# A change to a kernel

A Trainium2 kernel in Tile for eight cores. Each change is traced through the code before it is run; then its result is given, and at the end why.

## The inputs

From the reference program:

~~~python
D_MODEL = 1024
BATCH = 1
SEQ = 512
DEPTH = 1
N_META = 16
CHUNK = 64
PAD = CHUNK - N_META
M_HEADS = 4
R_HEADS = 4
HEAD_DIM = D_MODEL // (M_HEADS + R_HEADS)
M_WIDTH = M_HEADS * HEAD_DIM
R_WIDTH = R_HEADS * HEAD_DIM
MIX_WIDTH = M_WIDTH + R_WIDTH
PROJ_WIDTH = 4 * M_WIDTH + 4 * R_WIDTH + 2 * M_HEADS
PEER_HEADS = 8
PEER_KEYS = 128
PEER_EXPERTS = PEER_KEYS * PEER_KEYS
PEER_TOPK = 16
PEER_QDIM = 256
PEER_TOKEN_BLOCK = 256
ROPE_BASE = 10000.0
EPS = 1e-6
kernel_name = "hymba_mlstm_retnet_peer_block"
F32 = jnp.float32
_drawn_inputs = setup_float32
def setup_float32(seed: int = 0) -> dict:
    key = jax.random.key(0)
    ks = jax.random.split(key, 16)
    nrm = jax.random.normal
    x = nrm(ks[0], (BATCH, SEQ, D_MODEL), F32)
    meta_tokens = nrm(ks[1], (N_META, D_MODEL), F32)
    norm1_w = 1.0 + 0.01 * nrm(ks[2], (DEPTH, D_MODEL), F32)
    w_in = nrm(ks[3], (DEPTH, D_MODEL, PROJ_WIDTH), F32) * D_MODEL ** -0.5
    i_bias = 0.1 * nrm(ks[4], (DEPTH, M_HEADS), F32)
    f_bias = jnp.linspace(3.0, 6.0, M_HEADS, dtype=F32)[None, :] + 0.01 * nrm(ks[5], (DEPTH, M_HEADS), F32)
    gate_bias = jnp.concatenate([i_bias, f_bias], axis=-1)
    m_norm_w = 1.0 + 0.01 * nrm(ks[6], (DEPTH, M_WIDTH), F32)
    r_norm_w = 1.0 + 0.01 * nrm(ks[7], (DEPTH, R_WIDTH), F32)
    w_out = nrm(ks[8], (DEPTH, MIX_WIDTH, D_MODEL), F32) * MIX_WIDTH ** -0.5
    norm2_w = 1.0 + 0.01 * nrm(ks[9], (DEPTH, D_MODEL), F32)
    peer_w_query = nrm(ks[10], (DEPTH, D_MODEL, PEER_HEADS * PEER_QDIM), F32) * D_MODEL ** -0.5
    peer_sub_keys = nrm(ks[11], (DEPTH, 2, PEER_KEYS, PEER_QDIM // 2), F32) * (PEER_QDIM // 2) ** -0.5
    peer_w_down = nrm(ks[12], (DEPTH, PEER_EXPERTS, D_MODEL), F32) * D_MODEL ** -0.5
    peer_w_up = nrm(ks[13], (DEPTH, PEER_EXPERTS, D_MODEL), F32) * PEER_HEADS ** -0.5
    final_norm_w = 1.0 + 0.01 * nrm(ks[14], (D_MODEL,), F32)
    return {"x": x, "meta_tokens": meta_tokens, "norm1_w": norm1_w, "w_in": w_in,
            "gate_bias": gate_bias, "m_norm_w": m_norm_w, "r_norm_w": r_norm_w, "w_out": w_out,
            "norm2_w": norm2_w, "peer_w_query": peer_w_query, "peer_sub_keys": peer_sub_keys,
            "peer_w_down": peer_w_down, "peer_w_up": peer_w_up, "final_norm_w": final_norm_w}
def setup_float32(seed=0):
    import zlib
    import numpy as np
    out = dict(_drawn_inputs(seed))
    spreads = {}
    factors = {'m_norm_w': 23.843, 'r_norm_w': 41.726, 'norm2_w': 21.29, 'final_norm_w': 33.123}
    for name, (base, spread) in spreads.items():
        noise = np.random.default_rng([zlib.crc32(name.encode()), seed]).standard_normal(out[name].shape)
        drawn = base * np.exp(spread * noise) if base else spread * noise
        out[name] = __import__('jax').numpy.asarray(drawn.astype(out[name].dtype))
    for name, factor in factors.items():
        out[name] = (out[name] * factor).astype(out[name].dtype)
    return out
def setup_inputs():
    return {k: jnp.asarray(v).astype(jnp.bfloat16) for k, v in setup_float32(0).items()}
~~~

## The kernel

This version passes the check below. Parts that the changes do not touch are left out, as marked.

~~~python
import contextlib
import numpy as np
from concourse import mybir
import concourse.bass as bass
F32 = mybir.dt.float32
BF = mybir.dt.bfloat16
FH = mybir.dt.float16
U32 = mybir.dt.uint32
I32 = mybir.dt.int32
ALU = mybir.AluOpType
AF = mybir.ActivationFunctionType
AX = mybir.AxisListType
# ... lines 13 to 21 left out
def bc(ap, axis, n):
    shape = list(ap.shape)
    shape[axis] = n
    return ap.broadcast_to(shape)
def _cand_segments():
    segs, off = [], 0
    for k1 in range(8):
        n = 16 // (k1 + 1)
        segs.append((off, k1, n))
        off += n
    return segs, off, off + 8
def _tables():
# ... lines 34 to 38 left out
    rope = np.zeros((2, 128, 2, 528), np.float16)
    rope[0, :, 0] = 1.0
    rope[1, :, 0] = cs
    rope[1, :, 1] = sn
    core = np.zeros((8, 128, 16), np.float32)
# ... lines 44 to 52 left out
    code = np.zeros(ncand, np.int32)
    for off, k1, n in segs:
        code[off:off + n] = k1 * 16 + np.arange(n)
    code[o8:o8 + 8] = (np.arange(8) + 8) * 16
    return rope, core, np.ascontiguousarray(np.broadcast_to(code[None, :], (128, ncand)))
def kernel(tc, ins, outs):
    nc = tc.nc
    out = outs[0]
    V, S, G, T = nc.vector, nc.scalar, nc.gpsimd, nc.tensor
    segs, o8, NC = _cand_segments()
    rope_np, core_np, code_np = _tables()
    d_rope = nc.inline_tensor(rope_np, name="rope_tab")
    d_core = nc.inline_tensor(core_np, name="core_tab")
    d_code = nc.inline_tensor(code_np, name="code_tab")
    pid = nc.sync.partition_id()
    m4 = pid & 4
    mix = m4 >> 2
    hd = pid & 3
# ... lines 71 to 80 stand in the diff
    def after(inst, other):
# ... lines 82 to 87 stand in the diff
        cst["cc"] = cst["cm"].__enter__()
        cst["n"] = 0
    def closed():
        cst["cm"].__exit__(None, None, None)
    def a2a(dst, src, pat, form):
        cc = cst["cc"]
        r = cc.sems[cst["n"]]
        cst["n"] += 1
        inc = cc.remote_dma_broadcast_einops(dst, src, remote_sem=r, **{form: pat})
        cc.wait_inc(r, inc, acquire=[dst])
    wdT = P0.tile([128, 8, 2048], BF, name="wdT")
    wu = P0.tile([128, 16, 1024], BF, name="wu")
    xall = [P0.tile([128, 8, 8, 32], FH, name="xall%d" % i) for i in range(2)]
    ysend = [P0.tile([128, 8, 32], FH, name="ysend%d" % i) for i in range(2)]
    yrecv = [P0.tile([128, 8, 32], FH, name="yrecv%d" % i) for i in range(2)]
    act = P0.tile([128, 2, 16, 256], BF, name="act")
    q16 = P0.tile([128, 2, 2, 256], FH, name="q16")
    wq = P0.tile([128, 8, 256], BF, name="wq")
    keysT = P0.tile([128, 1, 256], BF, name="keysT")
    coreT = P0.tile([128, 16], F32, name="coreT")
    ident32 = P0.tile([128, 128], F32, name="ident32")
    tri32 = P0.tile([128, 128], F32, name="tri32")
    ones32 = P0.tile([128, 128], F32, name="ones32")
    nmask = P0.tile([128, 128], F32, name="nmask")
    ident16 = P0.tile([128, 128], FH, name="ident16")
    perm16 = P0.tile([128, 128], FH, name="perm16")
    identb = P0.tile([128, 128], BF, name="identb")
    iok = P0.tile([128, 16, 16], FH, name="iok")
    ion = P0.tile([128, 128], I32, name="ion")
    code = P0.tile([128, NC], I32, name="code")
    h2 = [P0.tile([128, 8, 32], F32, name="h2_%d" % i) for i in range(2)]
    wrow = P0.tile([24, 128], BF, name="wrow")
    wvf = P0.tile([128, 3, 8], F32, name="wvf")
    onesb = P0.tile([128, 128], BF, name="onesb")
    isM = coreT[:, 0:1]
    isR = coreT[:, 1:2]
    V.memset(onesb[:], 1.0)
    epst = P0.tile([128, 1], F32, name="epst")
    V.memset(epst[:], EPS)
    V.memset(ones32[:], 1.0)
    G.affine_select(ident32[:], ones32[:], [[-1, 128]], ALU.is_equal, 0.0, base=0, channel_multiplier=1)
    G.affine_select(tri32[:], ones32[:], [[1, 128]], ALU.is_ge, 0.0, base=0, channel_multiplier=-1)
    G.tensor_scalar(nmask[:], tri32[:], -1.0e4, 1.0e4, ALU.mult, ALU.add)
    G.tensor_copy(ident16[:], ident32[:])
    G.tensor_copy(identb[:], ident32[:])
    G.tensor_copy(perm16[:, 0:64], ident32[:, 64:128])
    G.tensor_copy(perm16[:, 64:128], ident32[:, 0:64])
    warm = P0.tile([128, 512], BF, name="warm")
    V.memset(warm[:], 0.0)
    wbk = wps.tile([128, 512], F32, name="wbk")
    def heat(n, w=None, m=None):
        w = warm[:, 0:128] if w is None else w
        m = warm[:] if m is None else m
        for _ in range(n):
            hm = T.matmul(wbk[:, 0:m.shape[-1]], w, m, start=True, stop=True)
        return hm
    heat(24)
    P1 = tc.alloc_tile_pool(name="mixer", bufs=1)
    wo = P1.tile([128, 8, 1024], BF, name="wo")
    xmine = P1.tile([32, 2, 1024], BF, name="xmine")
    xT = P1.tile([128, 8, 528], BF, name="xT")
    w1 = P1.tile([128, 8], BF, name="w1")
    wg = P1.tile([128, 8, 8], BF, name="wg")
    wsrc = ins["w_in"][0].rearrange("(k p) c -> p k c", p=128)
    wbase = m4 * 512 + hd * 128
    nc.sync.dma_start_transpose(out=xT[:, :, 0:16], in_=ins["meta_tokens"][:, :])
    nc.sync.dma_start_transpose(out=xT[:, :, 16:528], in_=ins["x"][0])
    gb = P1.tile([128, 8], BF, name="gb")
    nc.scalar.dma_start(out=w1[:], in_=ins["norm1_w"][0].rearrange("(k p) -> p k", p=128))
    nc.scalar.dma_start(out=gb[:], in_=bc(ins["gate_bias"][0:1, :], 0, 128))
    nc.scalar.dma_start(out=wg[:], in_=wsrc[:, :, 4096:4104])
    wosrc = ins["w_out"][0].rearrange("(h p) d -> p h d", p=128)
    nc.scalar.dma_start(out=wo[:, :, 0:256], in_=wosrc[:, :, 0:256])
    S.preload_act_table_set("natural_log_exp_and_others")
    win = P1.tile([128, 8, 514], BF, name="win")
    rope = P1.tile([128, 2, 528], FH, name="rope")
    def load_win(q):
        nc.sync.dma_start(out=win[:, :, 128 * q:128 * q + 128], in_=wsrc[:, :, bass.ds(wbase + 512 * q, 128)])
    nc.sync.dma_start(out=coreT[:], in_=d_core[bass.ds(pid, 1), :, :].rearrange("o p f -> p (o f)"))
    load_win(0)
    load_win(1)
    nc.sync.dma_start(out=rope[:], in_=d_rope[bass.ds(mix, 1), :, :, :].rearrange("o p a f -> p (o a) f"))
    load_win(2)
    load_win(3)
    nw2 = P1.tile([128, 2, 128], BF, name="nw2")
# ... lines 173 to 190 stand in the diff
    for k in range(8):
        if k in (2, 6):
            G.tensor_tensor(sq[:, k, :], xT[:, k, :], xT[:, k, :], ALU.mult)
        else:
            S.activation(sq[:, k, :], xT[:, k, :], AF.Square)
        xo = V.tensor_scalar(xw[:, k, :], xT[:, k, :], wvf[:, 0, k:k + 1], None, ALU.mult)
    g4 = P1.tile([128, 8, 2, 4], F32, name="g4")
    g4o = V.tensor_tensor(g4[:], wg[:].rearrange("p k (a h) -> p k a h", a=2),
                    bc(bc(coreT[:, 8:12].unsqueeze(1).unsqueeze(1), 1, 8), 2, 2), ALU.mult)
    with nc.allow_low_precision(reason="selection of one bf16 weight"):
        V.tensor_reduce(win[:, :, 512:514], g4[:], AX.X, ALU.add)
    after(g4o, xo)
    gbs = P1.tile([128, 2, 4], F32, name="gbs")
    V.tensor_tensor(gbs[:], gb[:].rearrange("p (a h) -> p a h", a=2),
                    bc(coreT[:, 8:12].unsqueeze(1), 1, 2), ALU.mult)
    gbias = P1.tile([128, 2], F32, name="gbias")
    V.tensor_reduce(gbias[:], gbs[:], AX.X, ALU.add)
    for k in (0, 2):
        hmm = heat(3, m=xw[:, k, 0:512])
    G.iota(iok[:], [[1, 16], [0, 16]], base=0, channel_multiplier=0, allow_small_or_imprecise_dtypes=True)
    G.iota(ion[:], [[1, 128]], base=0, channel_multiplier=0)
    def tk(c):
        return (0, 16) if c == 0 else (16 + 128 * (c - 1), 128)
    ssb = bank([128, 18])
    ssum = P1.tile([128, 5], F32, name="ssum")
    V.memset(ssum[:], 1024.0)
    for c in range(5):
        o, n = tk(c)
        for k in range(8):
            smm = T.matmul(ssb[:n, c:c + 1], sq[:, k, o:o + n], onesb[:, 0:1], start=k == 0, stop=k == 7)
            if k == 0:
                after(smm, hmm)
# ... lines 223 to 225 left out
        return P1.tile([128, w], F32, name=name)
    lrs, rstd = sm("lrs"), sm("rstd")
    S.activation(lrs[:], ssum[:], AF.Ln, scale=1.0 / 1024, bias=epst[:])
    S.activation(rstd[:], lrs[:], AF.Exp, scale=-0.5)
    qT = P1.tile([128, 512], FH, name="qT")
    kT = P1.tile([128, 528], FH, name="kT")
    qr = P1.tile([128, 512], FH, name="qr")
    kr = P1.tile([128, 528], FH, name="kr")
    qb = bank([128, 512])
    for k in range(8):
        qmm = T.matmul(qb[:], win[:, k, 0:128], xw[:, k, 16:528], start=k == 0, stop=k == 7)
        if k == 0:
            after(qmm, smm)
    graw = P1.tile([128, 5, 2], F32, name="graw")
    V.memset(graw[:], 0.0)
    for c in range(5):
        o, n = tk(c)
        for k in range(8):
            gmm = T.matmul(ssb[:n, 8 + 2 * c:10 + 2 * c], xw[:, k, o:o + n], win[:, k, 512:514], start=k == 0, stop=k == 7)
            if k == 0:
                after(gmm, qmm)
    V.tensor_copy(graw[:, 1:5, :], ssb[:, 10:18].rearrange("p (c a) -> p c a", a=2))
    V.tensor_copy(graw[:16, 0, :], ssb[:16, 8:10])
    kmb = bank([128, 16])
    for k in range(8):
        kmm = T.matmul(kmb[:], win[:, k, 128:256], xw[:, k, 0:16], start=k == 0, stop=k == 7)
        if k == 0:
            after(kmm, gmm)
    kb = bank([128, 512])
    for k in range(8):
        T.matmul(kb[:], win[:, k, 128:256], xw[:, k, 16:528], start=k == 0, stop=k == 7)
    zeros = P1.tile([128, 128], F32, name="zeros")
    G.memset(zeros[:], 0.0)
    gi, ff, e1, lf, lfm = sm("gi"), sm("ff"), sm("e1"), sm("lf"), sm("lfm")
    pre, FF, u = sm("pre"), sm("FF"), sm("u")
    V.tensor_tensor(ff[:], graw[:, :, 1], rstd[:], ALU.mult)
    V.tensor_scalar(ff[:], ff[:], gbias[:, 1:2], None, ALU.add)
    V.tensor_single_scalar(e1[:], ff[:], -80.0, ALU.max)
    S.activation(e1[:], e1[:], AF.Exp, scale=-1.0)
    e1ln = S.activation(e1[:], e1[:], AF.Ln, bias=1.0)
    V.tensor_tensor(gi[:], graw[:, :, 0], rstd[:], ALU.mult)
    V.tensor_scalar(gi[:], gi[:], gbias[:, 0:1], isM, ALU.add, ALU.mult)
    V.scalar_tensor_tensor(lf[:], e1[:], -1.0, ff[:], ALU.mult, ALU.min)
    V.scalar_tensor_tensor(lf[:], lf[:], isM, coreT[:, 2:7], ALU.mult, ALU.add)
    V.memset(lfm[:], 0.0)
    V.tensor_copy(lfm[:16, 0:1], lf[:16, 0:1])
    V.tensor_copy(lfm[:, 1:5], lf[:, 1:5])
    V.tensor_tensor_scan(pre[:], lfm[:], zeros[:, 0:5], 0.0, ALU.add, ALU.add)
    V.tensor_tensor(pre[:], pre[:], lfm[:], ALU.subtract)
    fb = bank([128, 8])
    T.matmul(fb[:, 0:5], tri32[:], lfm[:], start=True, stop=False)
    fmm = T.matmul(fb[:, 0:5], ones32[:], pre[:], start=False, stop=True)
    uu = V.tensor_tensor(u[:], gi[:], fb[:, 0:5], ALU.subtract)
    dg = P1.tile([128, 5, 128], F32, name="dg")
    Mb = P1.tile([128, 512], F32, name="Mb")
# ... lines 281 to 288 stand in the diff
            if c == 0:
                T.matmul(ubm[:], ones32[:16, :], dg[:16, 0, 0:16], start=True, stop=True)
                V.tensor_reduce(m0[:], ubm[:], AX.X, ALU.max)
                V.tensor_single_scalar(m0[:], m0[:], 0.0, ALU.max)
# ... lines 293 to 318 stand in the diff
                          reason="gate chain first")
    kmc = V.tensor_copy(kr[:, 0:16], kmb[:])
    after(kmc, uu)
    rotate(qT, qr, 0, 256, 16)
    rotate(kT, kr, 0, 16, 0)
    rotate(kT, kr, 16, 272, 0)
    vt = P1.tile([128, 5, 129], FH, name="vt")
    on = P1.tile([128, 4, 128], F32, name="on")
    th = P1.tile([128, 4, 128], F32, name="th")
# ... lines 328 to 342 stand in the diff
    post = P1.tile([128, 4, 128], F32, name="post")
    V.tensor_scalar(nwr[:], nw2[:, 1, :], isR, None, ALU.mult)
    V.tensor_scalar(nwb[:], nw2[:, 0, :], isM, None, ALU.mult)
    onw = P1.tile([128, 4, 128], F32, name="onw")
    mcol, emr = sm("mcol", 4), sm("emr", 4)
# ... lines 348 to 373 stand in the diff
    hh = P1.tile([128, 4, 128], F32, name="hh")
    den, dneg = sm("den", 4), sm("dneg", 4)
    bst = P1.tile([128, 4, 6], F32, name="bst")
    mv = P1.tile([128, 4, 2], F32, name="mv")
# ... lines 378 to 515 stand in the diff
            for k in range(8):
                mm(b[:], wq[:, k, 128 * p:128 * p + 128], xall[hf][:, :, k, :], start=k == 0, stop=k == 7)
            S.copy(q16[:, hf, p, :].rearrange("p (g r t) -> p r g t", g=2, r=8), b[:].rearrange("p r (g t) -> p r g t", g=2))
        fence()
    def down(hf, *es_):
        for e in es_:
            b = bank([128, 2, 256], tag="dn")
            for i in range(2):
                for k in range(8):
                    mm(b[:, i, :].rearrange("p (r f) -> p r f", r=8), wdT[:, k, 128 * (e + i):128 * (e + i) + 128],
                             xall[hf][:, :, k, :], start=k == 0, stop=k == 7)
# ... lines 527 to 541 stand in the diff
                mm(b[:, i, p, :], q16[:, hf, p, 128 * i:128 * i + 128], keysT[:, 0, 128 * p:128 * p + 128], start=True, stop=True)
        op = V.scalar_tensor_tensor(scp[:].rearrange("p t a n -> p (t a) n"),
                               b[:].rearrange("p t a n -> p (t a) n").bitcast(I32), -128,
# ... lines 545 to 550 stand in the diff
        scr = [rp.tile([128, 128], F32, name="scr%d" % i) for i in range(4)]
        for t in range(2):
            for p in range(2):
                vm_ = V.max(s16[:, t, p, 0:8], scf[:, t, p, :])
                if gate is not None and t + p == 2:
                    after(vm_, gate)
        for t in range(2):
            for p in range(2):
                V.match_replace(scr[2 * t + p][:], s16[:, t, p, 0:8], scf[:, t, p, :], -3.0e38)
        for t in range(2):
            for p in range(2):
                V.max(s16[:, t, p, 8:16], scr[2 * t + p][:])
        ii = rp.tile([128, 2, 2, 16], I32, name="ii")
        ih = rp.tile([128, 2, 2, 16], FH, name="ih")
        cand = rp.tile([128, 2, NC], F32, name="cand")
        for off, k1, n in segs:
            V.tensor_tensor(cand[:, :, off:off + n], bc(s16[:, :, 0, k1:k1 + 1], 2, n), s16[:, :, 1, 0:n], ALU.add)
        V.tensor_tensor(cand[:, :, o8:o8 + 8], s16[:, :, 0, 8:16], bc(s16[:, :, 1, 0:1], 2, 8), ALU.add)
        V.tensor_single_scalar(ii[:], s16[:].bitcast(I32), 127, ALU.bitwise_and)
        V.tensor_copy(ih[:], ii[:])
        ci = cand[:].bitcast(I32)
        V.scalar_tensor_tensor(ci, ci, -256, bc(code[:].unsqueeze(1), 1, 2), ALU.bitwise_and, ALU.bitwise_or)
        top = rp.tile([128, 2, 16], F32, name="top")
        scr2 = [rp.tile([128, NC], F32, name="scrb%d" % i) for i in range(2)]
# ... lines 575 to 580 left out
        kk = rp.tile([128, 2, 2, 16], I32, name="kk")
        kf = rp.tile([128, 2, 2, 16], FH, name="kf")
        ti = top[:].bitcast(I32)
# ... lines 584 to 586 left out
        ex = rp.tile([128, 2, 16], F32, name="ex")
        zz = rp.tile([128, 2], F32, name="zz")
        V.tensor_tensor(ex[:], top[:], bc(top[:, :, 0:1], 2, 16), ALU.subtract)
        xe = S.activation(ex[:], ex[:], AF.Exp)
        for o in behind:
            after(xe, o)
        trip = rp.tile([128, 3, 2, 16], FH, name="trip")
        eq = rp.tile([128, 2, 2, 16, 16], FH, name="eq")
        for a in range(2):
            V.tensor_tensor(eq[:, a], bc(kf[:, a].unsqueeze(2), 2, 16), bc(iok[:].unsqueeze(1), 1, 2), ALU.is_equal)
        for a in range(2):
            V.tensor_tensor(eq[:, a], eq[:, a], bc(ih[:, :, a, :].unsqueeze(3), 3, 16), ALU.mult)
        with nc.allow_low_precision(reason="sum of one nonzero small integer"):
            for a in range(2):
                V.tensor_reduce(trip[:, a], eq[:, a].rearrange("p t k s -> p t s k"), AX.X, ALU.add)
        V.tensor_reduce(zz[:], ex[:], AX.X, ALU.add)
        V.reciprocal(zz[:], zz[:])
        V.tensor_tensor(trip[:, 2], ex[:], bc(zz[:].unsqueeze(2), 2, 16), ALU.mult)
        return trip
    def rout_send(trip, hold=False):
        rsend = rp.tile([16, 8, 3, 32], FH, name="rsend")
        rrecv = rrecvs[0 if hold else 1]
        for a in range(3):
            b = bank([16, 2, 8, 16], FH)
            for t in range(2):
                tp(b[:, t].rearrange("p r f -> p (r f)"), trip[:, a, t, :], ident16[:])
            rs_ = S.copy(rsend[:, :, a, :].rearrange("p r (t f) -> p r t f", t=2), b[:].rearrange("p t r f -> p r t f"))
        fence()
        if hold:
            G.tensor_copy(rrecv[:, 0, 0:2], wdT[:, 0, 1024:2048:512])
            opened(4, rrecvs[0][:], rrecvs[1][:], grecv[:])
        a2a(rrecv[:], rsend[:], "R p S a f -> S (R p) a f", "rearrange")
        return rrecv, rs_
    def onehot(rrecv, g, gate=None):
        A = ohp.tile([128, 128, 16], FH, name="A")
        B = ohp.tile([128, 128, 16], FH, name="B")
        ts = slice(16 * g, 16 * g + 16)
        op = V.tensor_tensor(A[:], iot[:], bc(rrecv[:, 0, ts].unsqueeze(1), 1, 128), ALU.is_equal)
        V.tensor_tensor(B[:], iot[:], bc(rrecv[:, 1, ts].unsqueeze(1), 1, 128), ALU.is_equal)
        V.tensor_tensor(B[:], B[:], bc(rrecv[:, 2, ts].unsqueeze(1), 1, 128), ALU.mult)
        if gate is not None:
            after(op, gate)
        return A, B
    def gate_tile(hf, g, AB):
        gs2 = gsend[:, hf].rearrange("p s i t -> p (s i) t")
        A, B = AB
        for q in range(4):
            b = bank([128, 4, 128])
            for i in range(4):
                mm(b[:, i, :], B[:, :, 4 * q + i], A[:, :, 4 * q + i], start=True, stop=True)
            last = S.copy(gs2[:, :, 16 * g + 4 * q:16 * g + 4 * q + 4], b[:].rearrange("p t i -> p i t"))
        fence()
        return last
    def gate_send(hf):
        a2a(grecv[:, hf], gsend[:, hf], "R p S i f -> S p R i f", "rearrange")
    wusrc = ins["peer_w_up"][0].rearrange("(e p) d -> p e d", p=128)
    def load_wu(lo, hi, src):
        g = V.tensor_copy(wu[:, lo:hi, 0:1].rearrange("p a b -> p (a b)"), src)
        for i in range(lo, hi, 2):
            nc.sync.dma_start(out=wu[:, i:i + 2, :], in_=wusrc[:, i:i + 2, :])
        return g
# ... lines 648 to 663 stand in the diff
    g4_ = down(1, 2, 4)
# ... lines 665 to 671 stand in the diff
    gate_tile(0, 0, oh)
    oh = onehot(r0, 1)
# ... lines 674 to 680 stand in the diff
    oh = onehot(r1, 1)
    glu = down(1, 12, 14)
    glast = gate_tile(1, 1, oh)
    gate_send(1)
    closed()
    acc = P2.tile([128, 2, 8, 32], F32, name="acc")
    s2f = P2.tile([128, 2, 8, 32], BF, name="s2f")
    hwf = P2.tile([128, 2, 8, 32], F32, name="hwf")
    for hf in range(2):
        for e in range(16):
            a4 = act[:, hf, e].rearrange("p (r f) -> p r f", r=8)
            V.tensor_tensor(a4, a4, grecv[:, hf, :, e, :], ALU.mult)
    def up(hf, ds, tag="bk"):
        b = bank([128, len(ds), 256], tag=tag)
        fence()
        for i, d in enumerate(ds):
            for e in range(16):
                mm(b[:, i, :], wu[:, e, 128 * d:128 * d + 128], act[:, hf, e, :], start=e == 0, stop=e == 15)
        return b
    rcvs = {}
    for hf, d0, n in ((0, 0, 8), (1, 0, 4), (1, 4, 3), (1, 7, 1)):
        rcvs[hf, d0] = P2.tile([128, 8, n, 32], BF, name="rcv%d%d" % (hf, d0))
    def send(hf, d0, n, banks, behind=None):
        snd = P2.tile([128, 8, n, 32], BF, name="snd%d%d" % (hf, d0))
        rcv = rcvs[hf, d0]
        o = 0
        for b in banks:
            m = b.shape[1]
            cp = S.copy(snd[:, :, o:o + m, :], b[:].rearrange("p d (s f) -> p s d f", s=8))
            if behind is not None:
                after(cp, behind.pop(0))
                behind = behind or None
            o += m
        a2a(rcv[:], snd[:], "R p S d f -> S p R d f", "rearrange")
        return rcv
    def absorb(hf, d0, n, rcv):
        hs = slice(d0, d0 + n)
        V.tensor_reduce(acc[:, hf, hs], rcv[:].rearrange("p r d f -> p d f r"), AX.X, ALU.add)
        V.tensor_tensor(h2[hf][:, hs], h2[hf][:, hs], acc[:, hf, hs], ALU.add)
        sq_ = S.activation(s2f[:, hf, hs], h2[hf][:, hs], AF.Square)
        V.tensor_tensor(hwf[:, hf, hs], h2[hf][:, hs], bc(wvf[:, 2, hs].unsqueeze(2), 2, 32), ALU.mult)
        return sq_
    orecvs = [b[0:32].rearrange("p h s i t -> p (h s i t)").rearrange("p (r d) -> p r d", r=8) for b in (gsend, grecv)]
    def final(hf):
        osend = P2.tile([32, 1024], BF, name="osend%d" % hf)
# ... lines 726 to 768 left out
~~~

## The check

Each version is built for the chip and then run in the instruction-level simulator with its race detector on. The run must end, and the outputs must be finite and agree with the reference within bounds. A version can fail by a data race, a semaphore race, a deadlock, NaN or inf, wrong values, a read of memory that it has not written, or a refusal by the build. The simulator fills memory that was never written with NaN and refuses most reads of bytes that still belong to an earlier tile. Tile gives a tile its slot at its first write; tiles of one tag take their slots in the order in which the code first writes them, while other ready work may be reordered; a deadlock over slots is found when the kernel is built.

## Change 1, to the kernel above

~~~diff
--- before.py
+++ after.py
@@ -71,10 +71,15 @@
     es = contextlib.ExitStack()
     P0 = es.enter_context(tc.sbuf_pool(name="keep", bufs=1))
     wps = es.enter_context(tc.psum_pool(name="wps", bufs=1))
-    pst = contextlib.ExitStack()
-    ps = pst.enter_context(tc.psum_pool(name="ps", bufs=7))
-    pools = {"bk": ps}
-    def bank(shape, dt=F32, tag="bk"):
+    pools = {"bk": es.enter_context(tc.psum_pool(name="ps2", bufs=4)),
+             "dn": es.enter_context(tc.psum_pool(name="ps3", bufs=3))}
+    rot = {"n": 0}
+    def bank(shape, dt=F32, tag=None):
+        if tag is None:
+            tag = "bk"
+            if rot["n"] is not None:
+                tag = "bk" if rot["n"] % 7 < 4 else "dn"
+                rot["n"] += 1
         return pools[tag].tile(shape, dt, name=tag, tag=tag)
     def bcast(dst, src, rows=128):
         nc.sync.dma_start(out=dst, in_=src)
@@ -82,6 +87,22 @@
         tc.add_manual_dep(inst.ins, other.ins.name,
                           mybir.DependencyInfo(mybir.DependencyClass.NoSync, mybir.DependencyReason.DATA),
                           reason="issue order")
+    def seq(*insts):
+        for a, b in zip(insts, insts[1:]):
+            after(b, a)
+    st = {"cur": None, "prev": None}
+    def note(inst):
+        if st["prev"] is not None:
+            after(inst, st["prev"])
+            st["prev"] = None
+        st["cur"] = inst
+        return inst
+    def mm(*a, **k):
+        return note(T.matmul(*a, **k))
+    def tp(*a, **k):
+        return note(T.transpose(*a, **k))
+    def fence():
+        st["prev"] = st["cur"]
     cst = {}
     def opened(n, *bufs):
         cst["cm"] = tc.collective(replica_groups=RG, shared_outs=list(bufs), sems=n)
@@ -173,18 +194,17 @@
     nc.sync.dma_start(out=nw2[:, 0, :], in_=bc(ins["m_norm_w"][0:1, bass.ds(hd * 128, 128)], 0, 128))
     nc.sync.dma_start(out=nw2[:, 1, :], in_=bc(ins["r_norm_w"][0:1, bass.ds(hd * 128, 128)], 0, 128))
     for i in range(2):
+        nc.sync.dma_start(out=xmine[:, i, :], in_=ins["x"][0, bass.ds(pid * 32 + 256 * i, 32), :])
+    nc.sync.dma_start(out=wrow[8:16, :], in_=ins["norm2_w"][0].rearrange("(k p) -> k p", p=128))
+    nc.sync.dma_start(out=wrow[16:24, :], in_=ins["final_norm_w"].rearrange("(k p) -> k p", p=128))
+    nc.sync.dma_start(out=wrow[0:8, :], in_=ins["norm1_w"][0].rearrange("(k p) -> k p", p=128))
+    for i in range(2):
         nc.sync.dma_start_transpose(out=wdT[:, :, 512 * i:512 * i + 512],
                                     in_=ins["peer_w_down"][0, 512 * i:512 * i + 512, :])
     nc.sync.dma_start_transpose(out=keysT[:], in_=ins["peer_sub_keys"][0].rearrange("a n q -> (a n) q"))
     for i in range(1, 4):
         nc.sync.dma_start(out=wo[:, :, 256 * i:256 * i + 256], in_=wosrc[:, :, 256 * i:256 * i + 256])
-    for i in range(2):
-        nc.sync.dma_start(out=xmine[:, i, :], in_=ins["x"][0, bass.ds(pid * 32 + 256 * i, 32), :])
-    nc.sync.dma_start(out=wrow[8:16, :], in_=ins["norm2_w"][0].rearrange("(k p) -> k p", p=128))
-    nc.sync.dma_start(out=wrow[16:24, :], in_=ins["final_norm_w"].rearrange("(k p) -> k p", p=128))
-    nc.sync.dma_start(out=wrow[0:8, :], in_=ins["norm1_w"][0].rearrange("(k p) -> k p", p=128))
     nc.sync.dma_start(out=code[:], in_=d_code[:, :])
-    nc.sync.dma_start(out=wq[:], in_=ins["peer_w_query"][0].rearrange("(k p) c -> p k c", p=128))
     V.tensor_copy(wvf[:, 0, :], w1[:])
     xw = P1.tile([128, 8, 528], FH, name="xw")
     sq = P1.tile([128, 8, 528], BF, name="sq")
@@ -281,8 +301,9 @@
     m0 = sm("m0", 1)
     ubm = bank([128, 16])
     ub, lnr = sm("ub"), sm("lnr")
-    def running(c0, c1, behind=None):
+    def running(c0, c1):
         ubc = bank([128, 256])
+        sc_ = []
         for c in range(c0, c1):
             n = tk(c)[1]
             V.tensor_scalar(dg[:n, c, :n], ident32[:n, :n], u[:n, c:c + 1], None, ALU.mult)
@@ -293,26 +314,23 @@
             else:
                 lo = 128 * (c - 1)
                 bl = lo % 256
-                um = T.matmul(ubc[:, bl:bl + 128], ones32[:], dg[:, c, :], start=True, stop=True)
-                if behind is not None:
-                    after(um, behind)
-                V.tensor_tensor_scan(Mb[:, lo:lo + 128], ubc[:, bl:bl + 128], zeros[:],
-                                     m0[:, 0:1] if c == 1 else Mb[:, lo - 1:lo], ALU.max, ALU.max)
+                mm(ubc[:, bl:bl + 128], ones32[:], dg[:, c, :], start=True, stop=True)
+                sc_.append(V.tensor_tensor_scan(Mb[:, lo:lo + 128], ubc[:, bl:bl + 128], zeros[:],
+                                                m0[:, 0:1] if c == 1 else Mb[:, lo - 1:lo], ALU.max, ALU.max))
+        return sc_
     running(0, 3)
     V.tensor_copy(FF[:], fb[:, 0:5])
     V.tensor_scalar(lnr[:], lrs[:], -0.5, float(-0.5 * np.log(128.0)), ALU.mult, ALU.add)
     V.tensor_tensor(ub[:], u[:], lnr[:], ALU.add)
-    def rotate(dst, raw, lo, hi, off, behind=None):
+    def rotate(dst, raw, lo, hi, off):
         n = hi - lo
         b = bank([128, n])
-        rm = T.matmul(b[:], perm16[:], raw[:, lo:hi], start=True, stop=True)
-        if behind is not None:
-            after(rm, behind)
+        mm(b[:], perm16[:], raw[:, lo:hi], start=True, stop=True)
         t1 = P1.tile([128, n], FH, name="rt1_%d_%d" % (off, n))
         t2 = P1.tile([128, n], FH, name="rt2_%d_%d" % (off, n))
-        V.tensor_tensor(t2[:], b[:], rope[:, 1, off + lo:off + hi], ALU.mult)
+        v1 = V.tensor_tensor(t2[:], b[:], rope[:, 1, off + lo:off + hi], ALU.mult)
         (G if n > 16 else V).tensor_tensor(t1[:], raw[:, lo:hi], rope[:, 0, off + lo:off + hi], ALU.mult)
-        V.tensor_tensor(dst[:, lo:hi], t1[:], t2[:], ALU.add)
+        return v1, V.tensor_tensor(dst[:, lo:hi], t1[:], t2[:], ALU.add)
     for cp in (S.copy(qr[:], qb[:]), S.copy(kr[:, 16:528], kb[:])):
         tc.add_manual_dep(cp.ins, e1ln.ins.name,
                           mybir.DependencyInfo(mybir.DependencyClass.NoSync, mybir.DependencyReason.DATA),
@@ -328,15 +346,16 @@
     for c in range(5):
         G.tensor_copy(vt[:tk(c)[1], c, 128:129], isM[:tk(c)[1]])
     def values(c0, c1):
+        ons = []
         for c in range(c0, c1):
             o, n = tk(c)
             b = bank([128, 256])
             for k in range(8):
-                vm = T.matmul(b[:n, :], xw[:, k, o:o + n], win[:, k, 256:512], start=k == 0, stop=k == 7)
+                mm(b[:n, :], xw[:, k, o:o + n], win[:, k, 256:512], start=k == 0, stop=k == 7)
             S.activation(vt[:n, c, 0:128], b[:n, 0:128], AF.Copy, scale=rstd[:n, c:c + 1])
             if c > 0:
-                V.tensor_scalar(on[:, c - 1, :], b[:, 128:256], rstd[:, c:c + 1], -80.0, ALU.mult, ALU.max)
-        return vm
+                ons.append(V.tensor_scalar(on[:, c - 1, :], b[:, 128:256], rstd[:, c:c + 1], -80.0, ALU.mult, ALU.max))
+        return ons
     nwb = P1.tile([128, 128], F32, name="nwb")
     nwr = P1.tile([128, 128], F32, name="nwr")
     sg = P1.tile([128, 4, 128], F32, name="sg")
@@ -348,26 +367,29 @@
     V.scalar_tensor_tensor(mcol[:], lrs[:, 1:5], -0.5, FF[:, 1:5], ALU.mult, ALU.add)
     def sides(half):
         hs = slice(2 * half, 2 * half + 2)
-        S.activation(th[:, hs], on[:, hs], AF.Exp, scale=-1.0)
+        first = S.activation(th[:, hs], on[:, hs], AF.Exp, scale=-1.0)
         S.activation(th[:, hs], th[:, hs], AF.Ln, bias=1.0)
         S.activation(th[:, hs], th[:, hs], AF.Exp, scale=-1.0)
+        return first
     def mcols(half):
         hs = slice(2 * half, 2 * half + 2)
         mcb = bank([128, 2])
         for c in range(2):
             lo = 256 * half + 128 * c
-            T.matmul(mcb[:, c:c + 1], Mb[0:1, lo:lo + 128], ones32[0:1, 0:1], start=True, stop=True)
-        V.tensor_tensor(mcol[:, hs], mcol[:, hs], mcb[:], ALU.add)
+            mm(mcb[:, c:c + 1], Mb[0:1, lo:lo + 128], ones32[0:1, 0:1], start=True, stop=True)
+        mo = V.tensor_tensor(mcol[:, hs], mcol[:, hs], mcb[:], ALU.add)
         S.activation(emr[:, hs], mcol[:, hs], AF.Exp, scale=-1.0)
+        return mo
     def sides2(half):
         hs = slice(2 * half, 2 * half + 2)
         if half:
-            S.activation(sg[:, hs], th[:, hs], AF.Identity, scale=isM, bias=isR)
+            so = S.activation(sg[:, hs], th[:, hs], AF.Identity, scale=isM, bias=isR)
         else:
-            V.tensor_scalar(sg[:, hs], th[:, hs], isM, isR, ALU.mult, ALU.add)
+            so = V.tensor_scalar(sg[:, hs], th[:, hs], isM, isR, ALU.mult, ALU.add)
         G.tensor_tensor(onw[:, hs], on[:, hs], bc(nwr[:].unsqueeze(1), 1, 2), ALU.mult)
         G.tensor_tensor(post[:, hs], th[:, hs], onw[:, hs], ALU.mult)
         G.tensor_tensor(post[:, hs], post[:, hs], bc(nwb[:].unsqueeze(1), 1, 2), ALU.add)
+        return so
     Dm = P1.tile([128, 5, 512], FH, name="Dm")
     dd = P1.tile([128, 4, 128], F32, name="dd")
     Pm = P1.tile([128, 5, 512], FH, name="Pm")
@@ -378,138 +400,156 @@
     rh = sm("rh", 4)
     yy = P1.tile([128, 4, 128], FH, name="yy")
     def attend(half):
+        dds, pms = [], []
         for c in range(2 * half + 3):
             o, n = tk(c)
             lo, hi = max(128 * max(c - 1, 0), 256 * half), 256 * half + 256
             dl = 128 * (c - 1)
             if c > 0 and dl >= 256 * half:
-                V.scalar_tensor_tensor(dd[:, c - 1, :], Mb[:, dl:dl + 128], u[:, c:c + 1], nmask[:], ALU.subtract, ALU.max)
+                dds.append(V.scalar_tensor_tensor(dd[:, c - 1, :], Mb[:, dl:dl + 128], u[:, c:c + 1], nmask[:], ALU.subtract, ALU.max))
                 S.activation(Dm[:, c, dl:dl + 128], dd[:, c - 1, :], AF.Exp, scale=-1.0, bias=lnr[:, c:c + 1])
                 if dl + 128 < hi:
                     S.activation(Dm[:, c, dl + 128:hi], Mb[:, dl + 128:hi], AF.Exp, scale=-1.0, bias=ub[:, c:c + 1])
             else:
                 S.activation(Dm[:n, c, lo:hi], Mb[:n, lo:hi], AF.Exp, scale=-1.0, bias=ub[:n, c:c + 1])
-            b = bank([128, 256])
-            smm_ = T.matmul(b[:n, 0:hi - lo], kT[:, o:o + n], qT[:, lo:hi], start=True, stop=True)
-            V.tensor_tensor(Pm[:n, c, lo:hi], b[:n, 0:hi - lo], Dm[:n, c, lo:hi], ALU.mult)
-        return smm_
-    def outs(half):
-        b = bank([128, 2, 129])
+            if c % 2 == 0:
+                b2 = bank([128, 2, 256])
+            b = b2[:, c % 2, :]
+            mm(b[:n, 0:hi - lo], kT[:, o:o + n], qT[:, lo:hi], start=True, stop=True)
+            pms.append(V.tensor_tensor(Pm[:n, c, lo:hi], b[:n, 0:hi - lo], Dm[:n, c, lo:hi], ALU.mult))
+        return dds, pms
+    def outs(half, i, b):
+        c = 2 * half + i
+        for jj in range(c + 2):
+            n = tk(jj)[1]
+            mm(b[:, i, :], Pm[:n, jj, 128 * c:128 * c + 128], vt[:n, jj, :], start=jj == 0, stop=jj == c + 1)
+    def finish_a(half, b):
+        hs = slice(2 * half, 2 * half + 2)
+        o = [V.scalar_tensor_tensor(dneg[:, hs], b[:, :, 128], -1.0, emr[:, hs], ALU.mult, ALU.max)]
+        o.append(V.tensor_tensor(den[:, hs], b[:, :, 128], dneg[:, hs], ALU.max))
+        o.append(V.reciprocal(den[:, hs], den[:, hs]))
+        return o
+    def finish_b(half, b):
+        hs = slice(2 * half, 2 * half + 2)
+        o = []
         for i in range(2):
             c = 2 * half + i
-            for jj in range(c + 2):
-                n = tk(jj)[1]
-                om = T.matmul(b[:, i, :], Pm[:n, jj, 128 * c:128 * c + 128], vt[:n, jj, :], start=jj == 0, stop=jj == c + 1)
-        return b, om
-    def finish(half, b):
-        hs = slice(2 * half, 2 * half + 2)
-        V.scalar_tensor_tensor(dneg[:, hs], b[:, :, 128], -1.0, emr[:, hs], ALU.mult, ALU.max)
-        V.tensor_tensor(den[:, hs], b[:, :, 128], dneg[:, hs], ALU.max)
-        V.reciprocal(den[:, hs], den[:, hs])
+            o.append(V.scalar_tensor_tensor(hh[:, c, :], b[:, i, 0:128], den[:, c:c + 1], sg[:, c, :], ALU.mult, ALU.mult))
         for i in range(2):
             c = 2 * half + i
-            V.scalar_tensor_tensor(hh[:, c, :], b[:, i, 0:128], den[:, c:c + 1], sg[:, c, :], ALU.mult, ALU.mult)
-            V.bn_stats(bst[:, c, :], hh[:, c, :])
-            V.bn_aggr(mv[:, c, :], bst[:, c, :])
-        S.activation(rh[:, hs], mv[:, hs, 1], AF.Ln, bias=epst[:])
+            o.append(V.bn_stats(bst[:, c, :], hh[:, c, :]))
+        for i in range(2):
+            c = 2 * half + i
+            o.append(V.bn_aggr(mv[:, c, :], bst[:, c, :]))
+        ln_ = S.activation(rh[:, hs], mv[:, hs, 1], AF.Ln, bias=epst[:])
         S.activation(rh[:, hs], rh[:, hs], AF.Exp, scale=-0.5)
         for i in range(2):
             c = 2 * half + i
-            V.scalar_tensor_tensor(hh[:, c, :], hh[:, c, :], mv[:, c, 0:1], post[:, c, :], ALU.subtract, ALU.mult)
-            S.activation(yy[:, c, :], hh[:, c, :], AF.Copy, scale=rh[:, c:c + 1])
+            o.append(V.scalar_tensor_tensor(hh[:, c, :], hh[:, c, :], mv[:, c, 0:1], post[:, c, :], ALU.subtract, ALU.mult))
+            yo = S.activation(yy[:, c, :], hh[:, c, :], AF.Copy, scale=rh[:, c:c + 1])
+        return o, ln_, yo
     def deliver(half, behind):
-        hs = slice(2 * half, 2 * half + 2)
         yb = bank([128, 256], FH)
         for i in range(2):
             c = 2 * half + i
-            ty = T.transpose(yb[:, 128 * i:128 * i + 128], yy[:, c, :], ident16[:])
-            if i == 0:
-                after(ty, behind)
-        V.tensor_copy(ysend[half][:].rearrange("p s f -> p (s f)"), yb[:])
+            tp(yb[:, 128 * i:128 * i + 128], yy[:, c, :], ident16[:])
+        fence()
+        yc = V.tensor_copy(ysend[half][:].rearrange("p s f -> p (s f)"), yb[:])
+        after(yc, behind)
         if half == 0:
             G.tensor_copy(yrecv[0][:, 0, 0:2], wdT[:, 0, 0:1024:512])
             G.tensor_copy(yrecv[0][:, 1, 0:2], keysT[:, 0, 0:2])
             opened(4, yrecv[0][:], yrecv[1][:], xall[0][:], xall[1][:])
         a2a(yrecv[half][:], ysend[half][:], "R p S f -> S p R f", "rearrange")
-    values(0, 3)
-    mcols(0)
-    attend(0)
-    sides(0)
-    sides2(0)
-    vmm = values(3, 5)
-    b0, _ = outs(0)
-    finish(0, b0)
-    rotate(qT, qr, 256, 512, 16, vmm)
-    rotate(kT, kr, 272, 528, 0, vmm)
-    running(3, 5, vmm)
-    mcols(1)
-    s1_ = attend(1)
-    sides(1)
-    sides2(1)
+        return yc
     xres = P1.tile([128, 2, 8, 32], F32, name="xres")
     for hf in range(2):
         b = bank([128, 8, 32], BF)
         for d in range(8):
-            T.transpose(b[:, d, :], xmine[:, hf, 128 * d:128 * d + 128], identb[0:32, 0:32])
+            tp(b[:, d, :], xmine[:, hf, 128 * d:128 * d + 128], identb[0:32, 0:32])
         S.copy(xres[:, hf], b[:])
     wvb2 = bank([128, 24], BF)
-    T.transpose(wvb2[:], wrow[:, :], identb[0:24, 0:24])
+    tp(wvb2[:], wrow[:, :], identb[0:24, 0:24])
     V.tensor_copy(wvf[:, 1:3, :], wvb2[:, 8:24].rearrange("p (a k) -> p a k", a=2))
-    deliver(0, s1_)
-    b1, o1_ = outs(1)
-    finish(1, b1)
-    def project(hf, behind=None):
-        hb = [bank([128, 4, 32]) for _ in range(2)]
-        s2 = P0.tile([128, 8, 32], BF, name="s2_%d" % hf)
-        hw = P0.tile([128, 8, 32], F32, name="hw_%d" % hf)
-        r2 = P0.tile([128, 32], F32, name="r2_%d" % hf)
-        xn = P0.tile([128, 8, 32], FH, name="xn_%d" % hf)
-        sb = bank([128, 32])
+    on0 = values(0, 3)
+    mo0 = mcols(0)
+    after(mo0, on0[-1])
+    _, pm0 = attend(0)
+    sides(0)
+    sg0 = sides2(0)
+    fence()
+    rq = rotate(qT, qr, 256, 512, 16)
+    rk = rotate(kT, kr, 272, 528, 0)
+    sc1 = running(3, 5)
+    fence()
+    on1 = values(3, 4)
+    fence()
+    b0 = bank([128, 2, 129])
+    for i in range(2):
+        outs(0, i, b0)
+    fence()
+    fa = finish_a(0, b0)
+    fb_, _, yo0 = finish_b(0, b0)
+    seq(pm0[-1], *rq, *rk, sg0, *fa, *fb_)
+    on1 += values(4, 5)
+    fence()
+    seq(fb_[-1], *on1, *sc1)
+    yc0 = deliver(0, sc1[-1])
+    wqg = V.tensor_copy(wq[:, 0, 0:2], ysend[0][:, 0, 0:2])
+    nc.sync.dma_start(out=wq[:], in_=ins["peer_w_query"][0].rearrange("(k p) c -> p k c", p=128))
+    dd1, pm1 = attend(1)
+    fence()
+    mo1 = mcols(1)
+    fence()
+    seq(yc0, wqg, *dd1, mo1, *pm1)
+    after(sides(1), yo0)
+    sides2(1)
+    s2, hw, r2, xn, hbs = {}, {}, {}, {}, {}
+    def project(hf):
+        hb = hbs[hf] = bank([128, 9, 32])
+        s2[hf] = P0.tile([128, 8, 32], BF, name="s2_%d" % hf)
+        hw[hf] = P0.tile([128, 8, 32], F32, name="hw_%d" % hf)
+        o = []
         for j in range(2):
             js = slice(4 * j, 4 * j + 4)
             for d in range(4):
                 dd = 4 * j + d
                 for h in range(8):
-                    pm = T.matmul(hb[j][:, d, :], wo[:, h, 128 * dd:128 * dd + 128], yrecv[hf][:, h, :], start=h == 0, stop=h == 7)
-                    if behind is not None:
-                        after(pm, behind)
-                        behind = None
-            V.tensor_tensor(h2[hf][:, js], hb[j][:], xres[:, hf, js, :], ALU.add)
-            S.activation(s2[:, js], h2[hf][:, js], AF.Square)
-            V.tensor_tensor(hw[:, js], h2[hf][:, js], bc(wvf[:, 1, js].unsqueeze(2), 2, 32), ALU.mult)
+                    mm(hb[:, dd, :], wo[:, h, 128 * dd:128 * dd + 128], yrecv[hf][:, h, :], start=h == 0, stop=h == 7)
+            o.append(V.tensor_tensor(h2[hf][:, js], hb[:, js], xres[:, hf, js, :], ALU.add))
+            S.activation(s2[hf][:, js], h2[hf][:, js], AF.Square)
+            o.append(V.tensor_tensor(hw[hf][:, js], h2[hf][:, js], bc(wvf[:, 1, js].unsqueeze(2), 2, 32), ALU.mult))
+        fence()
+        return o
+    def project_norm(hf):
+        r2[hf] = P0.tile([128, 32], F32, name="r2_%d" % hf)
+        sb = hbs[hf][:, 8, :]
         for k in range(8):
-            T.matmul(sb[:], onesb[:], s2[:, k, :], start=k == 0, stop=k == 7)
-        heat(5, m=s2[:].rearrange("p k f -> p (k f)"))
-        S.activation(r2[:], sb[:], AF.Ln, scale=1.0 / 1024, bias=epst[:])
-        S.activation(r2[:], r2[:], AF.Exp, scale=-0.5)
-        V.tensor_tensor(xn[:], hw[:], bc(r2[:].unsqueeze(1), 1, 8), ALU.mult)
-        return pm, xn
-    def spread(hf, xn):
-        a2a(xall[hf][:], xn[:], "R p k f -> S p R k f", "repeat")
-    pm, xn0 = project(0, o1_)
-    deliver(1, pm)
-    spread(0, xn0)
-    _, xn1 = project(1)
-    spread(1, xn1)
-    closed()
-    P1.release()
-    pst.close()
-    pools["bk"] = es.enter_context(tc.psum_pool(name="ps2", bufs=4))
-    pools["dn"] = es.enter_context(tc.psum_pool(name="ps3", bufs=3))
-    P2 = tc.alloc_tile_pool(name="peer", bufs=1, reuse_waits="tile")
-    st = {"cur": None, "prev": None}
-    def note(inst):
-        if st["prev"] is not None:
-            after(inst, st["prev"])
-            st["prev"] = None
-        st["cur"] = inst
-        return inst
-    def mm(*a, **k):
-        return note(T.matmul(*a, **k))
-    def tp(*a, **k):
-        return note(T.transpose(*a, **k))
-    def fence():
-        st["prev"] = st["cur"]
+            mm(sb, onesb[:], s2[hf][:, k, :], start=k == 0, stop=k == 7)
+        fence()
+        S.activation(r2[hf][:], sb, AF.Ln, scale=1.0 / 1024, bias=epst[:])
+        return S.activation(r2[hf][:], r2[hf][:], AF.Exp, scale=-0.5)
+    def spread(hf):
+        xn[hf] = P0.tile([128, 8, 32], FH, name="xn_%d" % hf)
+        xo_ = V.tensor_tensor(xn[hf][:], hw[hf][:], bc(r2[hf][:].unsqueeze(1), 1, 8), ALU.mult)
+        a2a(xall[hf][:], xn[hf][:], "R p k f -> S p R k f", "repeat")
+        return xo_
+    pj0 = project(0)
+    seq(pm1[-1], *pj0)
+    b1 = bank([128, 2, 129])
+    outs(1, 0, b1)
+    fence()
+    ex0 = project_norm(0)
+    outs(1, 1, b1)
+    fence()
+    fa = finish_a(1, b1)
+    xn0 = spread(0)
+    fb_, ln1, _ = finish_b(1, b1)
+    seq(pj0[-1], *fa, xn0, *fb_)
+    after(ln1, ex0)
+    note(heat(6))
+    fence()
+    deliver(1, fb_[-1])
     def query(hf):
         for p in range(2):
             b = bank([128, 8, 32])
@@ -527,15 +567,8 @@
             fence()
             glu = S.activation(act[:, hf, e:e + 2, :], b[:], AF.Gelu)
         return glu
-    iot = P2.tile([128, 128, 16], FH, name="iot")
-    G.iota(iot[:], [[1, 128], [0, 16]], base=0, channel_multiplier=0, allow_small_or_imprecise_dtypes=True)
-    gsend = P2.tile([128, 2, 8, 16, 32], BF, name="gsend")
-    grecv = P2.tile([128, 2, 8, 16, 32], BF, name="grecv")
-    rp = tc.alloc_tile_pool(name="route", bufs=2, reuse_waits="tile")
-    ohp = tc.alloc_tile_pool(name="onehot", bufs=2, reuse_waits="tile")
-    rrecvs = [P2.tile([128, 3, 32], FH, name="rrecv%d" % i) for i in range(2)]
     def scores(hf):
-        scp = rp.tile([128, 2, 2, 128], I32, name="scp")
+        scp = act[:, 1, 8 + 4 * hf:12 + 4 * hf, :].rearrange("p e f -> p (e f)").bitcast(I32).rearrange("p (t a n) -> p t a n", t=2, a=2)
         b = bank([128, 2, 2, 128])
         for i in range(2):
             for p in range(2):
@@ -545,6 +578,24 @@
                                bc(ion[:].unsqueeze(1), 1, 4), ALU.bitwise_and, ALU.bitwise_or)
         fence()
         return scp, op
+    rot["n"] = None
+    query(0)
+    down(0, 0)
+    scp0, op0 = scores(0)
+    down(0, 2)
+    project(1)
+    project_norm(1)
+    spread(1)
+    closed()
+    P1.release()
+    P2 = tc.alloc_tile_pool(name="peer", bufs=1, reuse_waits="tile")
+    iot = P2.tile([128, 128, 16], FH, name="iot")
+    G.iota(iot[:], [[1, 128], [0, 16]], base=0, channel_multiplier=0, allow_small_or_imprecise_dtypes=True)
+    gsend = P2.tile([128, 2, 8, 16, 32], BF, name="gsend")
+    grecv = P2.tile([128, 2, 8, 16, 32], BF, name="grecv")
+    rp = tc.alloc_tile_pool(name="route", bufs=2, reuse_waits="tile")
+    ohp = tc.alloc_tile_pool(name="onehot", bufs=2, reuse_waits="tile")
+    rrecvs = [P2.tile([128, 3, 32], FH, name="rrecv%d" % i) for i in range(2)]
     def route(hf, scp, behind=(), gate=None):
         scf = scp[:].bitcast(F32)
         s16 = rp.tile([128, 2, 2, 16], F32, name="s16")
@@ -648,16 +699,10 @@
     for i in range(2, 4):
         nc.sync.dma_start_transpose(out=wdT[:, :, 512 * i:512 * i + 512],
                                     in_=ins["peer_w_down"][0, 512 * i:512 * i + 512, :])
-    query(0)
-    down(0, 0)
-    scp0, op0 = scores(0)
-    gate = load_wu(0, 4, xall[1][:, 0, 0, 0:4])
-    after(gate, op0)
-    down(0, 2)
+    down(0, 4)
     query(1)
-    down(0, 4)
     scp1, _ = scores(1)
-    t0 = route(0, scp0, gate=gate)
+    t0 = route(0, scp0)
     down(0, 6)
     down(1, 0)
     r0, rs0 = rout_send(t0, True)
@@ -665,7 +710,7 @@
     t1 = route(1, scp1, (rs0, g4_))
     down(1, 6)
     down(0, 8, 10)
-    gate = load_wu(4, 10, r0[:, 0, 0:6])
+    gate = load_wu(0, 6, r0[:, 0, 0:6])
     r1, _ = rout_send(t1)
     oh = onehot(r0, 0, gate)
     down(0, 12)
@@ -674,7 +719,7 @@
     down(0, 14)
     gate_tile(0, 1, oh)
     gate_send(0)
-    gate = load_wu(10, 16, r1[:, 0, 0:6])
+    gate = load_wu(6, 16, r1[:, 0, 0:10])
     oh = onehot(r1, 0, gate)
     down(1, 8, 10)
     gate_tile(1, 0, oh)
~~~

### Trace

1. The hunks, in diff order.
 - PSUM: `ps` (7 slots) becomes tag `bk` (4) and tag `dn` (3), with `rot` choosing the tag.
 - `seq`, `note`, `mm`, `tp` and `fence` move up to the top of the kernel.
 - Loads: `xmine` and `wrow` come earlier, and the `wq` load leaves this place.
 - `running` and `rotate` use `mm` and return Vector instructions.
 - `values`, `sides`, `mcols` and `sides2` return instructions too.
 - `attend` packs two score tiles into one bank `b2`; `outs` and `finish` are split.
 - The driver is reordered with `fence` and `seq`; `wq` is loaded behind `wqg`.
 - `project` uses one bank `[128, 9, 32]`; `project_norm` and `spread` are separate.
 - `scp` becomes a view of `act`; `query(0)`, `down(0, 0)`, `scores(0)` and `down(0, 2)` run before `P1.release()`.
 - `load_wu` calls become (0, 6) and (6, 16).

2. PSUM totals: `wps` holds 1 bank, `bk` 4 and `dn` 3, which makes 8. The largest new tiles are `b2`, 2 * 256 * 4 = 2048 bytes, exactly one bank, and `hb`, 9 * 32 * 4 = 1152 bytes. Both fit.

3. Rotation by hand, from the printed calls: ssb 0, qb 1, kmb 2, kb 3 (`bk`); fb 4, ubm 5, ubc 6 (`dn`); three rotates 7 to 9 and xres 10 (`bk`); xres 11, wvb2 12 and values 13 (`dn`); values 14 and 15, mcols 16, attend 17 (`bk`); attend 18, rotates 19 and 20 (`dn`); the second ubc 21, values(3,4) 22, b0 23, values(4,5) 24 (`bk`); yb 25, attend(1) 26 and 27 (`dn`); 28 to 31 `bk`; deliver(1) 32 `dn`. Do 21 to 24 exceed their tag? They are four tiles on four slots, and 24 takes the slot of 17, which the second `pms` entry frees before the chain starts. The slots alone close.

4. Accumulation groups sharing a bank: `b2`, `hb`, `b0` and `b1` each finish one group before starting the next. In the Trainium skill's PSUM page a starting matmul clears bits, not data, so finished columns survive. `outs(1, 0, b1)` ends with `stop=jj == c + 1` before `outs(1, 1, b1)` starts. This closes.

5. The `seq` chain around half 0, on the Vector side: `seq(pm0[-1], *rq, *rk, sg0, *fa, *fb_)`, then `seq(fb_[-1], *on1, *sc1)`. `on1` has two entries (c=3, c=4) and `sc1` two scans (c=3, c=4). So the first scan must be issued after the c=4 `ons` entry, and that after the c=3 one, and that after `fb_[-1]`.

6. The Tensor side of the same stretch. `running(3, 5)` takes one `ubc = bank([128, 256])`. At c=3, lo=256 and bl=0, so `mm` writes columns 0:128 and the scan reads them. At c=4, lo=384 and bl=128, so `mm` writes columns 128:256 of the same tile, and a scan follows. Then `fence()` sets `prev` to the last noted matmul, the c=4 one. The first matmul of `values(3, 4)` gets `after(inst, st["prev"])`, so it follows the c=4 `ones32` matmul. After it come a fence, `outs(0, ...)`, a fence, and `values(4, 5)`.

7. Does the c=4 matmul wait for anything held behind `values`? `ubc` is 1024 bytes in one bank, over all 128 partitions. Tile orders same-bank accesses by two engines within a tensor, in traced order, even for disjoint columns. The Trainium skill's PSUM page gives the reason: a Tensor write and a Vector read in one bank and quadrant collide whether or not their columns differ. The scan of c=3 is traced before the matmul of c=4, so the c=4 matmul waits for scan c=3.

8. Joining the two: matmul c=4 waits for scan c=3; scan c=3 is placed by `seq` behind `on1[1]`; `on1[1]` reads the `values(4, 5)` bank; those matmuls stand behind `outs(0)`, behind `values(3, 4)`, and `values(3, 4)` stands by fence behind matmul c=4. That is a closed loop with no free choice in it. Even `on1[0]` alone closes it, because it reads `values(3, 4)`. The old version had `after(um, behind)` with `vmm` already issued and no chain on the scans, so the loop is new.

9. Does the same shape occur in `attend(1)`? `pm1[0]` waits for `mo1`, and `mo1` follows the `mcols(1)` matmuls, which are fenced behind the c=4 score matmul only. That matmul has its own bank (28), while the c=1 matmul waits for `pm1[0]`. The c=4 matmul can go first, so this one stays acyclic. In `project(0)` the second half waits for the Vector add of the first, which waits only on `pm1[-1]`; acyclic.

10. `seq` also places `sg0` behind `rk`, which is traced later. `rk` reads its bank, `rope` and the GpSimd product, none of which uses `sg`; no loop.

11. `scp` in `act[:, 1, 8 + 4 * hf:12 + 4 * hf, :]`: 4 * 256 * 2 = 2048 bytes equals 2 * 2 * 128 int32. hf=0 uses rows 8:12, and `down(1, 8, 10)` rewrites them only after `route(0)`. hf=1 uses 12:16, and `down(1, 12, 14)` comes after `route(1)`. Tracked on the same tile, this closes.

12. `wqg` writes two columns of `wq` from `ysend[0]`, written by `yc0`; the load then overwrites all of `wq` before `query(0)`. `load_wu(6, 16, r1[:, 0, 0:10])` has ten columns for ten rows. Both close.

13. Weighing: the loop of step 8 lies in the dependency graph, on every schedule, and is met when the instructions are ordered at build. It rests on the same-bank ordering of `ubc`; without that, the c=4 write could meet the c=3 scan in one bank. The forecast is a deadlock found in `running(3, 5)` against `seq(fb_[-1], *on1, *sc1)`.

Verdict before the run: it deadlocks (chance of passing: 24 in 100).

### Result

The version deadlocked.

~~~text
concourse.bass_interp.DeadlockException: Deadlock detected!
Core 0, ins I-570, InstTensorScalarPtr from kernel.py::318 deadlocked waiting for instruction I-616, InstTensorScalarPtr from kernel.py::357 to start in instruction I-570
Core 0, ins I-572, InstMatmult from kernel.py::101 deadlocked waiting for instruction I-570, InstTensorScalarPtr from kernel.py::318 to complete in instruction I-572
Core 0, ins I-573, InstTensorScalarPtr from kernel.py::318 deadlocked waiting for instruction I-572, InstMatmult from kernel.py::101 to complete in instruction I-573
Core 0, ins I-573, InstTensorScalarPtr from kernel.py::318 deadlocked waiting for instruction I-570, InstTensorScalarPtr from kernel.py::318 to complete in instruction I-573
Core 0, ins I-575, InstMatmult from kernel.py::101 deadlocked waiting for instruction I-572, InstMatmult from kernel.py::101 to start in instruction I-575
Core 0, ins I-576, InstMatmult from kernel.py::101 deadlocked waiting for instruction I-575, InstMatmult from kernel.py::101 to start in instruction I-576
Core 0, ins I-580, InstMatmult from kernel.py::101 deadlocked waiting for instruction I-579, InstM
~~~

## Trying a fix

Steps 5 to 8 found this loop. I-570 and I-573 at line 318 are the c=3 and c=4 scans, I-572 the c=4 matmul, I-616 at line 357 `on1[1]`; the message is cut. `sc1[0]` must precede `fa`: placed merely after `fb_[-1]`, it would still close the loop.

~~~diff
--- before.py
+++ after.py
@@ -491,8 +491,8 @@
     fa = finish_a(0, b0)
     fb_, _, yo0 = finish_b(0, b0)
-    seq(pm0[-1], *rq, *rk, sg0, *fa, *fb_)
+    seq(pm0[-1], *rq, *rk, sc1[0], sg0, *fa, *fb_)
     on1 += values(4, 5)
     fence()
-    seq(fb_[-1], *on1, *sc1)
+    seq(fb_[-1], *on1, sc1[1])
     yc0 = deliver(0, sc1[-1])
     wqg = V.tensor_copy(wq[:, 0, 0:2], ysend[0][:, 0, 0:2])
~~~

Scan c=3 now waits only for the rotations and its own matmul, so the c=4 matmul, `values(3, 4)`, `outs(0)` and `values(4, 5)` can follow. Scan c=4 may stay last, since no matmul ahead of `on1` needs it. No bank is added and the rotation is unchanged. The remaining risk is a second loop hidden later, in `attend(1)` or around `project(0)`, where the printed edges look acyclic; a pass is likely. Chance of passing: 77 in 100.

The patched version passed the check.

The pass confirms that the loop of step 8 was the fault and that no second one stood behind it; the patched version was not run on a chip. The patch cures the fault and gives up the late place of scan c=3, now ahead of `sg0`. Separate tiles for the two matmuls would remove the wait of step 7; that was not run. "waits only for" omits `Mb[:, lo - 1:lo]` and `zeros`, which the scan also reads.

## Why change 1 failed

The deciding rule is Tile's: accesses by two engines to one bank of a tensor keep their traced order, whichever columns they touch. A manual edge that delays the earlier reader therefore delays the later matmul too. Before the change the same alternation was safe: `after(um, behind)` held the `ubc` matmuls, and through them the scans, behind `vmm`, while no printed edge held a `values` matmul behind a `ubc` matmul.

On a chip. The build stops while the instructions are being ordered, so no program exists and nothing reaches a chip.

The trace in hindsight. The forecast was right, and by the true cause: step 8 decided it, joining the same-bank wait of step 7 to the `seq` order of step 5.

Two phrases are false. Step 1 says that `seq` moves up with `note`, `mm`, `tp` and `fence`; the diff removes no earlier `seq`, so it is new, and the loop is made with it. Step 9 says that the Vector add of the first half in `project(0)` "waits only on `pm1[-1]`". It also reads `hb`, so it waits for its first-half matmuls, and it reads `xres`. Its finding of no cycle does not change by that.

The slot counts of step 3 recount correctly from the printed calls. The failing run stopped too early to settle the clearances of steps 9 to 12. The patched version left the lines of steps 9, 11 and 12 as they were, kept `sg0` behind `rk`, now with `sc1[0]` between them, and passed, which agrees with them.

To carry over. When manual ordering edges are added to a reader of a PSUM tile, check whether a later matmul into that same bank waits for the reader, and whether anything now placed before the reader waits for that matmul through any chain of edges, by data, slot or fence.
